# A change to a kernel

A Trainium2 kernel in raw Bass. Each change is traced through the code before it is run; then its result is given, and at the end why.

## The inputs

From the reference program:

~~~python
D_MODEL = 2048
BATCH = 1
SEQ = 256
DEPTH = 1
N_HEADS = 8
N_KV_HEADS = 2
HEAD_DIM = 128
ATTN_WIDTH = N_HEADS * HEAD_DIM
KV_WIDTH = N_KV_HEADS * HEAD_DIM
ROPE_THETA = 500000.0
ROPE_FRACTION = 4
IDX_HEADS = 16
IDX_DIM = 64
TOPK_MAX = 256
Q_BLOCK = 128
POOL_GROUPS = 4
POOL_WINDOWS = (2, 4, 8, 16)
POOL_WIDTH = D_MODEL - ATTN_WIDTH
POOL_GROUP_DIM = POOL_WIDTH // POOL_GROUPS
MIX_WIDTH = ATTN_WIDTH + POOL_WIDTH
N_EXPERT_GROUPS = 4
EXPERTS_PER_GROUP = 8
N_EXPERTS = N_EXPERT_GROUPS * EXPERTS_PER_GROUP
EXPERT_TOPK = 2
D_EXPERT = 512
NORM_EPS = 1e-6
PROJ_SPLITS = (ATTN_WIDTH, KV_WIDTH, KV_WIDTH, IDX_HEADS * IDX_DIM, IDX_DIM, IDX_HEADS, POOL_WIDTH)
PROJ_WIDTH = sum(PROJ_SPLITS)
DEPTH_2 = 2
BLOCK = 128
LRU_WIDTH = 1024
LRU_BLOCKS = 8
LRU_BLOCK_DIM = LRU_WIDTH // LRU_BLOCKS
CONV_WIDTH = 4
LRU_C = 8.0
SWA_Q_HEADS = 16
SWA_KV_HEADS = 2
SWA_HEAD_DIM = 64
SWA_GROUP = SWA_Q_HEADS // SWA_KV_HEADS
SWA_WIDTH = SWA_Q_HEADS * SWA_HEAD_DIM
WINDOW = 128
def setup_inputs(seed=0):
    out = dict(first_inputs(seed))
    for name, value in second_inputs(seed + 1).items():
        if name != "x":
            out[name + "_2"] = value
    return out
def setup_inputs(seed=0):
    import zlib
    import numpy as np
    out = dict(_drawn_inputs(seed))
    spreads = {}
    factors = {'norm1_g': 5.511,
     'q_norm_g': 8.0,
     'k_norm_g': 8.0,
     'pool_scale': 5.719,
     'norm2_g': 3.677,
     'l0_gate_x_b_2': 64.0,
     'l0_gate_a_b_2': 64.0,
     'l0_sinks_2': 7.796,
     'l1_q_norm_2': 8.0,
     'l1_kv_norm_2': 8.0,
     'l1_lambda_q1_2': 21.667,
     'l1_lambda_q2_2': 17.362,
     'l1_subln_2': 36.375,
     'l0_conv_b_2': 3.555}
    for name, (base, spread) in spreads.items():
        noise = np.random.default_rng([zlib.crc32(name.encode()), seed]).standard_normal(out[name].shape)
        drawn = base * np.exp(spread * noise) if base else spread * noise
        out[name] = __import__('jax').numpy.asarray(drawn.astype(out[name].dtype))
    for name, factor in factors.items():
        out[name] = (out[name] * factor).astype(out[name].dtype)
    return out
~~~

## The kernel

This version passes the check below. Parts that the changes do not touch are left out, as marked.

~~~python
from contextlib import ExitStack
import numpy as np
import concourse.bass as bass
from concourse import mybir
ALU = mybir.AluOpType
ACT = mybir.ActivationFunctionType
AX = mybir.AxisListType
F32 = mybir.dt.float32
F32R = mybir.dt.float32r
I32 = mybir.dt.int32
P = 128
D = 2048
S = 256
# ... lines 14 to 51 left out
def constants():
# ... lines 53 to 60 left out
    for n, (head, rd, theta) in enumerate(((128, 32, 500000.0), (64, 16, 500000.0), (64, 64, 10000.0))):
        half = rd // 2
# ... lines 63 to 92 left out
LAST_OUT = ("wc", KD - 1)
HEADS = {"wb": 4, "wc": 5}
SPARE = {("wb", 2): 0, ("wb", 3): 1, ("wc", 2): 0, ("wc", 3): 1, ("wc", 4): 2}
# ... lines 96 to 117 left out
class Order:
# ... lines 119 to 126 left out
        self.halves_of = {}
        self.keys = []
        self.lo_by = []
        self.last_use = {}
        self.acc = []
# ... lines 132 to 136 left out
    def add(self, engine, *step):
        assert step not in self.at[engine], step
        self.steps[engine].append(step)
        self.at[engine][step] = len(self.steps[engine])
# ... lines 141 to 152 left out
    def load(self, n=1, by="dve"):
        for key, h in self.ahead[:n]:
            q = len(self.halves)
            self.halves.append([])
            self.keys.append(key)
            self.halves_of.setdefault(key, []).append(q)
            for unit, part in sources(key, h):
                self.halves[q].append(len(self.pieces))
                self.piece(unit, part, 6 * P if key[0] == "uq" else HALF, by, "lo", q)
            self.add("act", "hi", q)
            self.add(by, "lo", q)
            self.lo_by.append(by)
        del self.ahead[:n]
# ... lines 166 to 184 left out
    def proj(self, x, halves=None, post=None, loads=1, between=None, first=0):
# ... lines 186 to 296 left out
def order_a():
# ... lines 298 to 321 left out
    def scale_first(g):
# ... lines 323 to 325 left out
        for c in range(4 * g, 4 * g + 4):
            o.add("dve", "hl", "x0", c)
    def modulate(g):
        for c in range(4 * g, 4 * g + 5):
# ... lines 330 to 332 left out
            if c > 4 * g:
                o.add("dve", "hl", "x", c - 1)
    o.will_split([("p", n) for n in range(8)])
    for g in range(4):
        b = ADA_FIRST[g]
        for q in range(4):
            if g == 3 and q == 0:
                o.load(2)
# ... lines 341 to 352 left out
            if (g, q) == (3, 1):
                first = o.halves_of["p", 0][0]
                o.add("pe", "part", ("p", 0), 0)
                o.last_use[first] = ("part", ("p", 0), 0)
# ... lines 357 to 363 left out
    o.load(3)
    left = [(b, q) for b in (*ADA_FIRST[4:], *range(8, 24)) for q in range(4)]
    owed = [0.95]
    def between(rate=ADA_RATE[1]):
# ... lines 368 to 372 left out
        while owed[0] >= 1 and left:
            owed[0] -= 1
            b, q = left.pop(0)
# ... lines 376 to 385 left out
    for n in range(8):
        o.proj(("p", n), between=shifts, first=int(n == 0))
# ... lines 388 to 390 left out
    def topk(qt, part):
        o.add("dve", "topk", qt, part)
    def index():
        i = idx.pop(0)
        o.add("pe", "idx", i)
        o.add("act", "evac", ("idx", i))
        o.add("dve", "idx", i)
    def halfway(x):
        calls = [0]
        def step():
# ... lines 401 to 403 left out
            if calls[0] == 1 and x[1]:
                index()
        return step if x[0] == "q" else (lambda: between(ADA_RATE[2])) if x[0] == "qi" else between
    for x, post in rest:
        o.proj(x, post=post, between=halfway(x))
        if x in pool_at:
            o.add("dve", "pool", *pool_at[x])
        if x in pmm_at:
            for dc in range(2):
                item = ("pmm", (pmm_at[x], dc))
                o.add("pe", *item)
                o.acc.append(item)
                o.add("act", "evac", item)
        if x[0] == "q" and x[1]:
            index()
# ... lines 419 to 421 left out
    ada(*left.pop(0))
    index()
    while len(left) % 4:
        ada(*left.pop(0))
    index()
# ... lines 427 to 431 left out
    for n in range(KD):
        o.proj(("wp", n), halves=[o.halves_of["wo", n][0]], post="res", between=after if 0 < n < 14 else None)
# ... lines 434 to 441 left out
        if n == 13:
            o.split_mix("wo", 0)
            while len(left) % 4 or 23 - len(left) // 4 < 19:
                if len(left) % 4 == 0:
                    ada_t(23 - len(left) // 4)
                ada(*left.pop(0))
# ... lines 448 to 454 left out
    o.misc.append(("ssum", "wo"))
    def last():
        between(ADA_RATE[4])
    for n in range(KD):
        o.proj(("wo", n), halves=[o.halves_of["wo", n][1]], post="res", between=last)
# ... lines 460 to 470 left out
    o.add("dve", "ssum", "wo")
    o.add("act", "sqrtn", "wo")
    o.add("dve", "logits")
    for tt in range(NT):
        for q in range(4):
            o.add("pe", "h2t", (tt, q))
            o.acc.append(("h2t", (tt, q)))
# ... lines 478 to 492 left out
def order_bc():
    o = Order()
    rest = [(name, n) for name, lo, hi in (("bs", 0, 4), ("lx", 0, 4), ("bq", 4, 8), ("lx", 4, 8), ("bs", 4, 8), ("lg", 0, 8))
            for n in range(lo, hi)]
    o.will_split([("bq", n) for n in range(4)] + [("bk",), ("bv",)] + rest)
    o.will_split_mix("wb")
    ahead = [("cq", n) for n in range(6)] + [("ckv", n) for n in range(4)] + [("kr", 0)]
    ahead += [(name, n) for name in ("dk", "dq") for n in range(8)]
    ahead += [("dv", n, h) for n in range(4) for h in range(2)]
    ahead += [(name, n) for name in ("dg", "mg") for n in range(8)]
    ahead += [("uq", 4), ("uq", 5), ("uq", 0), ("uq", 1), ("ukv", 0), ("ukv", 1)]
    ahead += [("uq", 2), ("uq", 3)]
# ... lines 505 to 541 stand in the diff
    def lru_gates(p):
        for n in (2 * p, 2 * p + 1):
            o.add("pe", "lgate", n)
            if n % 2:
                o.acc.append(("lgate", n))
            o.add("act", "evac", ("lgate", n))
# ... lines 548 to 556 left out
    gates = [("lx", 3), ("bq", 6), ("lx", 6), ("bs", 5)]
    for x in rest:
        o.proj(x)
        if x in starts:
            o.job(jobs.pop(0))
# ... lines 562 to 565 left out
        if x in gates:
            p = gates.index(x)
# ... lines 568 to 581 left out
    for n in range(KD):
        o.proj(("wb", n), post="res", first=int(n < HEADS["wb"]))
    o.misc.append(("ssum", "cq"))
    for n in range(6):
        o.proj(("cq", n))
        o.lagged.append((2, o.sum_squares, ("cq", n)))
        if n == 1:
            o.add("dve", "ssum", "wb")
            o.add("act", "sqrtn", "wb")
        if n == 2:
            o.add("dve", "rstd", "wb")
    o.drain()
    o.add("dve", "ssum", "cq")
    o.add("act", "sqrtn", "cq")
    o.misc.append(("ssum", "ckv"))
    for n in range(4):
        o.proj(("ckv", n))
# ... lines 599 to 602 left out
    o.add("dve", "ssum", "ckv")
    o.add("act", "sqrtn", "ckv")
    o.add("dve", "ckvn")
    o.misc.append(("rcol2",))
    o.proj(("kr", 0), post="r")
# ... lines 608 to 610 left out
    for x in [(name, n) for name in ("dk", "dq") for n in range(8)]:
        o.proj(x)
        if latent:
            z = latent.pop(0)
            o.add("act", "ch", *z)
            o.add("dve", "cl", *z)
    for n in range(4):
        o.proj(("dv", n))
# ... lines 619 to 628 left out
    for k, x in enumerate([(name, n) for name in ("dg", "mg") for n in range(8)]):
        o.proj(x)
        if k % 2 == 0:
            j = djobs.pop(0)
# ... lines 633 to 639 left out
    def q_up(u):
        for h, c in enumerate((2 * u, 2 * u + 1)):
            o.proj(("qn", c) if c < 8 else ("qr", c - 8), halves=[o.halves_of["uq", u][h]],
                   post=None if c < 8 else "r")
    def kv_up(u):
        for c in (2 * u, 2 * u + 1):
            o.proj(("kn", c), halves=[o.halves_of["ukv", u][0]], loads=c % 2)
        o.proj(("vm", u), halves=[o.halves_of["ukv", u][1]])
# ... lines 648 to 659 left out
    for c in range(4, 8):
        o.proj(("kn", c), halves=[o.halves_of["ukv", c // 2][0]], loads=c % 2)
    o.job(mjobs[2])
    for u in (2, 3):
        o.proj(("vm", u), halves=[o.halves_of["ukv", u][1]])
    o.job(mjobs[3])
    o.mix_head("wc", 0, 1)
    for n in range(KD):
        o.proj(("wc", n), post="res", first=int(n < HEADS["wc"]))
    o.drain()
    o.add("dve", "ssum", "wc")
    o.add("act", "sqrtn", "wc")
    o.add("dve", "rstd", "wc")
    o.add("pe", "rwide")
    for g in range(len(FINAL)):
        o.add("dve", "final", g)
    return o
def chunks_of(m):
# ... lines 678 to 683 stand in the diff
def arrivals(k, o):
    at, count, p = [], [0] * LAND[k], 0
    while p < len(o.pieces):
        slot = p % LAND[k]
        count[slot] += 1
        for _ in range(2 if paired(k, o, p) else 1):
# ... lines 690 to 693 left out
def program(nc, t):
    with ExitStack() as ctx:
        def sb(name, shape, dt=F32):
            return ctx.enter_context(nc.sbuf_tensor(name, shape, dt))
        def sem(name):
            return ctx.enter_context(nc.semaphore(name))
# ... lines 700 to 746 left out
        acc = [ctx.enter_context(nc.psum_tensor(f"acc{i}", [P, 512], F32)) for i in range(2)]
        psS = ctx.enter_context(nc.psum_tensor("psS", [P, 4, S], F32))
        psT = ctx.enter_context(nc.psum_tensor("psT", [P, NT, 4, P], F32))
        psO = ctx.enter_context(nc.psum_tensor("psO", [P, 4, P], F32))
        psM = ctx.enter_context(nc.psum_tensor("psM", [P, 512], F32))
        bankS = [psS[:, 0:2, :].rearrange("p a b -> p (a b)"), psS[:, 2:4, :].rearrange("p a b -> p (a b)")]
        bankT = [psT[:, n, :, :].rearrange("p a b -> p (a b)") for n in range(2)]
# ... lines 754 to 761 left out
        moe = {n: sem(n) for n in ("pick_ready", "g_full", "g_copied", "gt_full", "xg_ready", "w_used",
                                   "h_copied", "ht_full", "hs_ready", "silu_done", "at_ready", "oe_ready",
                                   "sct_full", "sct_copied", "scj_ready", "scw_ready", "y_full", "y_added",
# ... lines 765 to 789 left out
        rcol, rq = small[:, 202:204], small[:, 204:206]
# ... lines 791 to 821 left out
        def moe_out(m):
            a = chunks_of(m)[0]
            return X[:, a:a + 5:4, :]
# ... lines 825 to 855 left out
        def _(sp):
            sp.dma_start(col[:, :], t["cols"]).then_inc(table_in, 16)
            sp.dma_start(cst[:, 0:P], t["const"][:, 0:P]).then_inc(table_in, 16)
            def stream(k, o, src, tiles=None):
                for p, (u, lo, floats) in enumerate(o.pieces):
# ... lines 861 to 881 left out
                    if o.units[u] == ("wi", 0) and lo:
                        sp.wait_ge(done[0]["pe"], A.at["pe"][("proj", ("p", 7))])
# ... lines 884 to 887 left out
            for s in early + list(range(4, SLOTS)):
# ... lines 889 to 892 left out
                elif s == 4:
                    sp.wait_ge(done[0]["pe"], max(A.at["pe"][("proj", ("wo", KD - 1))], A.at["pe"][("adaT", 23)]))
# ... lines 895 to 909 left out
                sp.wait_ge(done[1]["dve"], BC.at["dve"][("final", g)])
                sp.dma_start(t["out"][:, c:c + n, :], W(MIX + c, n)).then_inc(out_done, 16)
            sp.wait_ge(out_done, 16 * len(FINAL))
        @block.tensor
        def _(pe):
            def needs(k, engine, o, *step):
# ... lines 916 to 921 stand in the diff
            OE = W(mOE, 2).rearrange("p a s -> p (a s)")
            SJ = W(mSJ, 4)
            SW = W(mSW).rearrange("p a s -> p (a s)").rearrange("p (t c) -> p t c", t=NT)
            H2 = W(mH2, 16).rearrange("p a s -> p (a s)").rearrange("p (t d) -> p t d", t=NT)
            def gather(i):
                pe.wait_ge(moe["pick_ready"], i + 1)
# ... lines 928 to 932 left out
            def gather_t(i):
                pe.wait_ge(moe["g_copied"], i + 1)
                for c in range(4):
                    mm = pe.transpose(bGT[:, P * c:P * c + P], GS[:, P * c:P * c + P], ident)
                mm.then_inc(moe["gt_full"], 1)
            def spread(i):
                pe.wait_ge(moe["scw_ready"], i + 1)
                pe.wait_ge(moe["g_copied"], i + 2)
# ... lines 941 to 949 stand in the diff
                pe.wait_ge(unit_in[k][slot], value)
                return land[k][:, p % LAND[k], :]
            def attention(k, o, kind, j, jobs):
                n = jobs.index(j)
                qt, nk = qt_of(j), keys_of(j)
                q = slice(P * qt, P * qt + P)
                if kind == "S":
# ... lines 957 to 966 left out
                    elif j[0] == "b":
                        _, g, hh, _ = j
                        for c in range(2):
                            for half in range(2):
                                r = slice(64 * half, 64 * half + 64)
                                mm = pe.matmul(psS[:, 2 * half + c, 0:nk], W(bQ + 4 * g + 2 * hh + c)[r, 0, q],
                                               W(bK + g)[r, 0, 0:nk], start=True, stop=True, tile_position=(64 * half, 0))
                    elif j[0] == "d":
                        needs(k, "act", o, "evac", ("dq", 2 * j[1] + 1))
                        needs(k, "pool", o, "rms", ("dk", 2 * j[1] + 1))
                        for c in range(2):
                            for half in range(2):
                                r = slice(64 * half, 64 * half + 64)
                                mm = pe.matmul(psS[:, 2 * half + c, 0:nk], W(cDQ + 2 * j[1] + c)[r, 0, q],
                                               W(cDK + 2 * j[1] + c)[r, 0, 0:nk], start=True, stop=True,
                                               tile_position=(64 * half, 0))
                    else:
                        needs(k, "act", o, "evac", ("kn", 4 * j[1] + 3))
                        needs(k, "dve", o, "rot", ("qr", 3))
                        for c in range(2):
                            for half in range(2):
                                h = 4 * j[1] + 2 * c + half
                                pe.matmul(psS[:, 2 * half + c, 0:nk], W(cQN + h)[:, 0, q], W(cKN + h)[:, 0, 0:nk],
                                          start=True, stop=False)
                            for half in range(2):
                                r = slice(64 * half, 64 * half + 64)
                                mm = pe.matmul(psS[:, 2 * half + c, 0:nk], W(cQR + 2 * j[1] + c)[r, 0, q],
                                               W(cKR)[r, 0, 0:nk], start=False, stop=True, tile_position=(64 * half, 0))
# ... lines 995 to 1021 left out
            def product(k, o, x, i, bank):
                name, n = x if len(x) > 1 else (x[0], 0)
                last = True
                if name in ("qn", "qr"):
                    c = n if name == "qn" else 8 + n
                    q, rows, cols, wide = o.halves_of["uq", c // 2][c % 2], range(6), slice(0, 6 * P), False
                elif name == "kn":
                    q, rows, cols, wide = o.halves_of["ukv", n // 2][0], range(6, 10), slice(512 * (n % 2), 512 * (n % 2) + 512), False
                elif name == "vm":
                    q, rows, cols, wide = o.halves_of["ukv", n][1], range(6, 10), slice(0, HALF), True
                elif name in ("wp", "wo"):
                    h = int(name == "wo")
                    q, rows, cols, wide = o.halves_of["wo", n][h], range(8 - 8 * h, 16 - 8 * h), slice(0, HALF), False
                elif name in PAIRS:
                    q, rows, cols, wide = o.halves_of[(*x, i // 2)][i % 2], range(4 * i, 4 * i + 4), slice(0, HALF), True
                    last = i == 3
                else:
                    q, rows, cols, wide = o.halves_of[x][i], range(8 * i, 8 * i + 8), slice(0, HALF), False
# ... lines 1040 to 1053 left out
                if x == ("bq", 0):
                    order = [c - rows[0] for m in range(4 * i, 4 * i + 4) for c in chunks_of(m)]
                terms = [(a, b, c, kk) for kk in order for a, b, c in ((wh, HH, 0), (wl, HH, 1), (wh, HL, 2))]
                normed = {("p", 0): "x0", ("k", 0): "x", ("bq", 0): "moe", ("cq", 0): "wb"}.get(x)
                for tt in range(NT if wide else 1):
                    for z, (w, h, term, kk) in enumerate(terms):
                        if normed and term == 0:
                            needs(k, "dve", o, "hl", normed, rows[kk])
# ... lines 1062 to 1066 left out
                        if wide:
                            mm = pe.matmul(bank[:, S * tt:S * tt + S], h[rows[kk]][:, P * tt:P * tt + P], w[:, kk, :],
                                           start=(z == 0 and i == 0 and tt == 0), stop=stop, skip_group_check=True)
                        else:
                            mm = pe.matmul(bank[:, 0:S], w[:, kk, :], h[rows[kk]], start=(z == 0 and i == 0), stop=stop)
                mm.then_inc(done[k]["pe"], 1)
            READ = {"adaT": "adaT", "wiT": "wi", "ssx": "ssx", "nrm": "nrm", "rot": "rot", "cum": "place", "ssum": "ssum", "rcol": "rcol", "dn": "dn", "bvT": "bvT", "qss": "qrms", "beforeT": "list", "rcol2": "rcol2"}
            FIRST_SS = (("wb", KD - 1), ("cq", 0), ("ckv", 0))
            LAST = {"cq": 5, "ckv": 3}
            def run(k, o):
# ... lines 1077 to 1079 left out
                def bank_of(step):
                    if step[1] in SPARE:
# ... lines 1082 to 1086 left out
                        return (*bankS, psM[:, :])[SPARE[step[1]]]
                    n = o.acc.index(step)
                    if n >= 2:
                        prev = o.acc[n - 2]
                        x = prev[1] if prev[0] == "proj" else prev
                        needs(k, evac_by(x), o, "evac", x)
                    return acc[n % 2]
                def misc_free(item):
                    n = o.misc.index(item)
# ... lines 1096 to 1098 left out
                for step in o.steps["pe"]:
# ... lines 1100 to 1103 left out
                    if what in ("proj", "part"):
                        x = step[1]
                        i = step[2] if what == "part" else {"v": 3, "dv": 3, "qn": 0, "qr": 0, "kn": 0, "vm": 0, "wp": 0, "wo": 0}.get(x[0], 1)
                        product(k, o, x, i, bank_of(("proj", x)))
                        continue
                    if what == "ada":
# ... lines 1110 to 1112 left out
                        bank = psM[:, :] if b in o.small_bank else bankO
# ... lines 1114 to 1120 left out
                        for c in range(4):
                            mm = pe.matmul(bank[CAP * c:CAP * c + CAP, :], cB[:, 4 * q + c, :], w[c // 2][:, c % 2, :],
                                           start=(q == 0), stop=(q == 3), tile_position=(0, CAP * c))
                    elif what == "adaT":
# ... lines 1125 to 1129 left out
                        bank = psM[:, :] if step[1] in o.small_bank else bankT[1]
                        for c in range(4):
                            mm = pe.transpose(bank[:, P * c:P * c + P], AD[:, P * c:P * c + P], ident)
# ... lines 1133 to 1147 left out
                    elif what == "shiftW":
                        needs(k, "dve", o, "cols")
                        needs(k, "dve", o, "soft", 3)
                        mm = pe.matmul(bankS[0][:, 0:36], ones[:, :], W(36)[:, 0, 0:36], start=True, stop=True)
                    elif what == "logit":
                        n = step[1]
                        if n == 0:
                            misc_free(("ssum", "wo"))
                        needs(k, "dve", o, "res", ("wo", n))
# ... lines 1157 to 1159 left out
                    elif what == "ss" and step[1][0] == "wo":
                        needs(k, "dve", o, "sqsum", step[1])
# ... lines 1162 to 1165 left out
                    elif what == "ss" and step[1][0] == "wc":
                        x = step[1]
                        first = x != LAST_OUT
                        if first:
                            misc_free(("ssum", "wc"))
                            needs(k, "dve", o, "sqsum", x)
# ... lines 1172 to 1175 left out
                        for tt in range(NT):
                            mm = pe.matmul(psM[:, tt:tt + 1], sq[:, P * tt:P * tt + P], ones[:, 0:1],
                                           start=(first and tt == 0), stop=not first, skip_group_check=True)
                    elif what == "rwide":
                        needs(k, "dve", o, "rstd", "wc")
                        for tt in range(NT):
                            mm = pe.matmul(psM[:, P * tt:P * tt + P], ones[:, :], W(dRT)[:, 0, P * tt:P * tt + P], start=True, stop=True)
                    elif what == "ss":
                        x = step[1]
                        if x in FIRST_SS:
                            misc_free(("ssum", x[0]))
                        sq = W((aSQ if k == 0 else dSQ) + x[1] % 2)[:, 0, :]
                        if x[0] in ("wo", "wb"):
                            needs(k, "dve", o, "sqsum", x)
                            sq = W(aSA if k == 0 else dSA)[:, 0, :]
                        else:
                            needs(k, "act", o, "evac", x)
                        mm = pe.matmul(psM[:, 0:S], ones[:, :], sq, start=(x in FIRST_SS), stop=(x[1] == LAST.get(x[0], KD - 1)))
                    elif what == "scat":
                        m = step[1]
                        if m == 0:
                            needs(k, "dve", o, "weigh_out")
# ... lines 1198 to 1206 stand in the diff
                            mm = pe.matmul(psM[:, 0:S], ones[:, :], squares(0)[:, S * half:S * half + S],
                                           start=(half == 0), stop=(half == 1))
                    elif what in ("rcol", "rcol2"):
                        misc_free(step)
                        needs(k, "dve", o, "rstd", "moe" if what == "rcol" else "wb")
                        RT = W(dRT)[:, 0, :]
# ... lines 1213 to 1218 left out
                    elif what == "nrm":
# ... lines 1220 to 1222 left out
                        mm = pe.matmul(psM[:, 0:S], ones[:, :], W(aSQ + nr.index(x) % 2)[:, 0, :], start=True, stop=True)
                    elif what == "rot":
                        x = step[1]
                        n = o.early.index(step) if step in o.early else None
# ... lines 1227 to 1238 left out
                        mm = pe.matmul((bankS[x[1] % 2] if x[0] == "qr" else psM if n is None else bankT[0])[:, 0:S], K(rot_of(x)), rot_chunk(x), start=True, stop=True)
                    elif what == "idx":
# ... lines 1241 to 1243 left out
                        i = idx.index(step[1])
# ... lines 1245 to 1247 left out
                        for half in range(2):
                            r = slice(64 * half, 64 * half + 64)
                            mm = pe.matmul(psS[:, 2 * half, 0:nk], W(aQI + c)[r, 0, P * qt:P * qt + P],
                                           W(aKI)[r, 0, 0:nk], start=True, stop=True, tile_position=(64 * half, 0))
# ... lines 1252 to 1259 left out
                    elif what == "pmm":
# ... lines 1261 to 1264 left out
                        bank = bank_of(step)
                        for c in range(2):
                            mm = pe.matmul(bank[:, 0:S], PW[:, g, c, P * dc:P * dc + P], pooled(g)[:, c, :],
# ... lines 1268 to 1277 left out
                    elif what == "keep_busy":
                        for _ in range(9):
                            mm = pe.matmul(bankS[1][:, 0:S], ones[:, :], X[:, 0, :], start=True, stop=True)
# ... lines 1281 to 1287 left out
                    elif what == "h2t":
                        tt, q = step[1]
                        bank = bank_of(step)
                        needs(k, "dve", o, "res", ("wo", KD - 1))
                        for c in range(4):
                            mm = pe.transpose(bank[:, P * c:P * c + P], X[:, 4 * q + c, P * tt:P * tt + P], ident)
                    elif what == "lgate":
# ... lines 1295 to 1298 left out
                        if n % 2:
                            bank = bank_of(step)
                        else:
                            bank = psM[:, :]
# ... lines 1303 to 1306 left out
                        for g in range(2):
                            mm = pe.matmul(bank[:, S * g:S * g + S], GW[:, g, n, :], W(bY + n)[:, 0, :],
# ... lines 1309 to 1322 left out
            with pe.Fori(0, tiles) as i:
                pe.wait_ge(moe["xg_ready"], i + 1)
                pe.wait_ge(moe["h_copied"], i * 2 + 1)
                for s in range(8):
                    pe.wait_ge(tile_in[s], i * 16 + 16)
                    for c in range(4):
                        k = 4 * (s % 4) + c
                        mm = pe.matmul(bH[s // 4][CAP * c:CAP * c + CAP, :], XG[:, k % 4, k // 4, :],
                                       ring[:, s, 512 * c:512 * c + 512], start=(s % 4 == 0), stop=(s % 4 == 3),
                                       tile_position=(0, CAP * c))
                    mm.then_inc(moe["w_used"], 1)
                    if s == 0:
# ... lines 1335 to 1341 stand in the diff
                pe.wait_ge(moe["at_ready"], i + 1)
                for b in range(2):
                    for c in range(4):
                        mm = pe.transpose(bHT[b][:, P * c:P * c + P], HS[:, b, P * c:P * c + P], ident)
                mm.then_inc(moe["ht_full"], 1)
                spread(i)
# ... lines 1348 to 1358 left out
        def _(act):
# ... lines 1360 to 1364 left out
            def run(k, o):
# ... lines 1366 to 1369 left out
                def needs(engine, *step):
                    act.wait_ge(done[k][engine], o.at[engine][step])
                def evac(x):
                    item = ("proj", x) if ("proj", x) in o.at["pe"] else (*x, 3) if x[0] == "ada" else x
                    bank = None if x[0] in ("ada", "idx") else (*bankS, psM[:, :])[SPARE[x]] if x in SPARE else psM if item not in o.acc else acc[o.acc.index(item) % 2]
# ... lines 1375 to 1380 left out
                    a = bank[:, 0:S] if bank is not None else None
# ... lines 1382 to 1388 left out
                    if name == "kw":
                        for half in range(2):
                            act.activation(W(aKR)[64 * half:64 * half + 64, 0, :], bank[0:64, 0:S], ACT.Copy)
# ... lines 1392 to 1398 left out
                    if name == "dv":
                        needs("dve", "rcol2")
                        for tt in range(NT):
                            ins = act.activation(V_c[:, tt, 2 * n:2 * n + 2, :],
                                                 bank[:, S * tt:S * tt + S].rearrange("p (g d) -> p g d", d=P),
                                                 ACT.Copy, scale=rcol[:, tt:tt + 1])
                        return ins
                    if name in ("v", "vm"):
                        v = V_a if name == "v" else V_c
                        return act.activation(v[:, :, 2 * n:2 * n + 2, :],
                                              bank[:, :].rearrange("p (k g d) -> p k g d", k=NT, d=P), ACT.Copy)
                    if name == "idx":
                        qt, c = n
                        i = idx.index(n)
# ... lines 1413 to 1421 left out
                    if name in ("wp", "wo", "wb", "wc"):
                        if n >= 2:
                            needs("dve", "res", (name, n - 2))
                        elif name == "wp":
                            needs("dve", "idx", idx[-1])
                        elif name == "wo":
                            needs("dve", "res", ("wp", n + KD - 2))
# ... lines 1429 to 1432 left out
                    if name == "h2t":
                        tt, q = n
                        H2 = W(mH2, 16).rearrange("p a s -> p (a s)").rearrange("p (t d) -> p t d", t=NT)
                        return act.activation(H2[:, tt, 512 * q:512 * q + 512], bank[:, :], ACT.Copy)
                    if name == "bq":
# ... lines 1438 to 1444 left out
                    if name in ("bs", "dg"):
                        if name == "dg" and n == 0:
                            needs("pe", "proj", ("wb", KD - 1))
# ... lines 1448 to 1450 left out
                    if name == "lgate":
# ... lines 1452 to 1454 left out
                        return act.activation(W(bGR + n % 2)[:, 0, :], bank[:, S:2 * S], ACT.Sigmoid, bias=C("ga_b", n, 1))
                    if name in ("cq", "ckv"):
                        if n >= 2:
                            needs("pe", "ss", (name, n - 2))
                        elif name == "cq":
                            needs("dve", "sqsum", ("wb", KD - 2 + n))
# ... lines 1461 to 1467 left out
                for step in o.steps["act"]:
# ... lines 1469 to 1480 left out
                    elif what == "hi":
                        q = step[1]
                        if q >= PARTS:
                            needs("pe", *o.last_use[q - PARTS])
# ... lines 1485 to 1490 left out
                    elif what == "hh":
# ... lines 1492 to 1499 left out
                        else:
                            needs("dve", "res", (name, 4 * (c // 8) + c % 4 if name == "moe" else c))
                            if name == "wb" and c == 0:
                                needs("pe", "proj", ("lg", 7))
                            ins = act.activation(HHs[k][:, c, :], X[:, c, :], ACT.Copy,
                                                 scale=C("gain0" if name == "moe" else "gain1", c, 1))
                    elif what == "sqm":
                        m = step[1]
                        needs("dve", "res", ("moe", m))
                        if m == 7:
                            act.activation(small[:, 201:202], ones[:, 0:1], ACT.Sqrt)
                        ins = act.activation(squares(m).rearrange("p (a s) -> p a s", s=S), moe_out(m), ACT.Square)
# ... lines 1512 to 1514 left out
                    elif what == "mh":
# ... lines 1516 to 1519 left out
                        else:
                            needs("pe", "proj", ("q", 7) if name == "wo" else ("mg", 7))
# ... lines 1522 to 1629 left out
            def copy_gather(i, first=False):
# ... lines 1631 to 1635 left out
                act.activation(GS, acc[0][:, :], ACT.Copy).then_inc(moe["g_copied"], 1)
# ... lines 1637 to 1639 left out
            with act.Fori(0, tiles) as i:
                for b in range(2):
# ... lines 1642 to 1644 left out
                    act.activation(HS[:, b, :], bankS[b], ACT.Copy).then_inc(moe["h_copied"], 1)
# ... lines 1646 to 1650 left out
                act.activation(ST, acc[0][:, 0:S], ACT.Copy).then_inc(moe["sct_copied"], 1)
# ... lines 1652 to 1654 left out
        def _(dve):
# ... lines 1656 to 1679 left out
            def run(k, o):
# ... lines 1681 to 1685 left out
                def needs(engine, *step):
                    dve.wait_ge(done[k][engine], o.at[engine][step])
# ... lines 1688 to 1741 left out
                def attention_out(j):
                    n, qt = jobs.index(j), qt_of(j)
# ... lines 1744 to 1747 left out
                    if j[0] == "b":
                        for half in range(2):
                            r = slice(64 * half, 64 * half + 64)
                            mix = W(MIX + 8 + 4 * j[1] + 2 * j[2], 2)[r, :, q]
                            ins = dve.tensor_tensor(mix, psO[r, 2 * half:2 * half + 2, :], mix, ALU.mult)
# ... lines 1753 to 1759 left out
                for step in o.steps["dve"]:
# ... lines 1761 to 1783 left out
                    elif what == "hl":
# ... lines 1785 to 1807 left out
                    elif what == "adaT":
# ... lines 1809 to 1811 left out
                        then(dve.tensor_reduce(a, (psM[:, :] if b in o.small_bank else bankT[1]).rearrange("p (c r m) -> p c r m", c=4, m=CAP)[:, :, :, 0],
# ... lines 1813 to 1825 left out
                    elif what == "shiftW":
                        needs("pe", "shiftW")
                        ins = dve.tensor_copy(shw, bankS[0][:, 0:36])
                    elif what == "bvT":
                        needs("pe", "bvT")
                        for tt in range(NT):
                            v = psM[:, P * tt:P * tt + P].rearrange("p (g d) -> p g d", g=2)
                            ins = dve.tensor_scalar(V_b[:, tt, :, :].rearrange("p g (r d) -> p g r d", r=2),
                                                    v[:, :, None, :].to_broadcast([P, 2, 2, 64]), rcol[:, tt:tt + 1], None, ALU.mult)
# ... lines 1835 to 1849 left out
                    elif what == "rot":
# ... lines 1851 to 1854 left out
                        if step in o.early and not o.early.index(step):
                            dve.wait_ge(rest_in, 16)
                        turned = bankS[x[1] % 2] if x[0] == "qr" else bankT[0] if step in o.early else psM
# ... lines 1858 to 1866 left out
                    elif what == "idx":
# ... lines 1868 to 1871 left out
                        for h in range(2):
                            at = 16 * qt + 2 * c + h
                            ins = dve.scalar_tensor_tensor(out=sc, in0=W(aRL + 2 * (idx.index(step[1]) % 2) + h)[:, 0, 0:nk],
# ... lines 1875 to 1877 left out
                    elif what == "topk":
                        _, qt, part = step
                        nk = P * (qt + 1)
                        wk, causal = W(aWK + qt)[:, 0, 0:nk], K("causal", S * qt, nk)
                        if part == 0:
                            then(dve.tensor_tensor(wk, W(aSC + qt)[:, 0, 0:nk], causal, ALU.add))
                        for r in range(2):
# ... lines 1885 to 1887 left out
                            if r == 0 or part == 3:
                                then(ins)
                        if part == 3:
# ... lines 1891 to 1899 left out
                    elif what == "pool":
                        _, g, part = step
# ... lines 1902 to 1904 left out
                        if part == 0:
# ... lines 1906 to 1924 left out
                        ins = softmax_head(step[1])
                    elif what == "scale":
                        ins = softmax_tail(step[1])
                    elif what == "out":
                        ins = attention_out(step[1])
                    elif what == "res":
# ... lines 1931 to 1937 stand in the diff
                            ins = dve.tensor_tensor(X[:, n, :], X[:, n, :], tm, ALU.add)
                    elif what == "sqsum":
                        x = step[1]
                        if x[0] == "moe":
                            needs("act", "sqm", x[1])
                            ins = dve.tensor_tensor(squares(0), squares(0), squares(x[1]), ALU.add)
# ... lines 1944 to 1947 left out
                    elif what == "ssum":
                        name = step[1]
                        width = {"cq": 768, "ckv": 512}.get(name, D)
                        needs("pe", *(("ssm",) if name == "moe" else ("ss", (name, width // P - 1))))
# ... lines 1952 to 1963 left out
                    elif what == "weigh_out":
                        dve.wait_ge(moe["w_used"], tiles * SLOTS + SLOTS)
                        ins = dve.tensor_tensor(OE, bankO, GB, ALU.mult)
# ... lines 1967 to 1970 left out
                    elif what in ("rcol", "rcol2"):
                        needs("pe", what)
                        dve.tensor_copy(rcol, psM[:, 0:2])
                        ins = dve.tensor_scalar(rq, psM[:, 0:2], 64 ** -0.5, None, ALU.mult)
                    elif what == "evac":
                        x = step[1]
                        name, n = x if len(x) > 1 else (x[0], 0)
                        needs("pe", "proj", x)
                        bank = acc[o.acc.index(("proj", x)) % 2]
                        if name == "p":
                            ins = dve.tensor_tensor(pooled(n // 2)[:, n % 2, :], bank[:, 0:S], RT, ALU.mult)
# ... lines 1982 to 1984 left out
                        if name == "wc":
                            ins = dve.tensor_tensor(X[:, n, :], X[:, n, :], bank[:, 0:S], ALU.add)
# ... lines 1987 to 1989 left out
                        for g in range(2):
                            r = slice(64 * g, 64 * g + 64)
                            for half in range(2):
                                ins = dve.tensor_tensor(W(bK + g)[64 * half:64 * half + 64, 0, :], bank[r, 0:S], RT[r, :], ALU.mult)
                    elif what == "rstd":
                        needs("act", "sqrtn", step[1])
# ... lines 1996 to 2015 left out
                    elif what in ("cqn", "ckvn"):
                        name = what[:-1]
                        needs("act", "sqrtn", name)
# ... lines 2019 to 2025 left out
                    elif what == "logits":
                        needs("act", "sqrtn", "wo")
# ... lines 2028 to 2080 left out
                    elif what == "clear" and step[1] == 0:
# ... lines 2082 to 2087 left out
                        dve.memset(SJ[:, 2:4, :], 0.0).then_inc(moe["y_added"], 2)
                        ins = dve.memset(SL1, 0.0)
                    elif what == "clear":
                        dve.memset(SJ[:, 0:2, :], 0.0).then_inc(moe["scj_ready"], 1)
# ... lines 2092 to 2177 left out
            OE = W(mOE, 2).rearrange("p a s -> p (a s)")
            ST = W(mST).rearrange("p a s -> p (a s)")
            XG = W(mXG, 2).rearrange("p a s -> p (a s)").rearrange("p (c n m) -> p c n m", c=4, m=CAP)
            SJ = W(mSJ, 4)
            SW = W(mSW).rearrange("p a s -> p (a s)").rearrange("p (t c) -> p t c", t=NT)
            ybank = [psM[:, :], acc[1][:, :]]
# ... lines 2184 to 2194 left out
            def add_out(m, i):
                dve.wait_ge(moe["y_full"], i * 8 + m + 1)
# ... lines 2197 to 2211 left out
            with dve.Fori(0, tiles) as i:
                dve.wait_ge(moe["w_used"], i * SLOTS + SLOTS)
                dve.tensor_tensor(OE, bankO, GB, ALU.mult).then_inc(moe["oe_ready"], 1)
# ... lines 2215 to 2237 left out
            def needs(engine, *step):
                pool.wait_ge(done[1][engine], BC.at[engine][step])
# ... lines 2240 to 2354 left out
~~~

## The check

Each version is built for the chip and then run in the instruction-level simulator with its race detector on. The run must end, and the outputs must be finite and agree with the reference within bounds. A version can fail by a data race, a semaphore race, a deadlock, NaN or inf, wrong values, a read of memory that it has not written, or a refusal by the build. The simulator fills memory that was never written with NaN and refuses most reads of bytes that still belong to an earlier tile.

## Change 1, to the kernel above

~~~diff
--- before.py
+++ after.py
@@ -505,37 +505,45 @@
     o.will_split(ahead)
     o.ahead += [(("ukv", n), h) for h in range(2) for n in (2, 3)]
     o.will_split_mix("wc")
-    o.load(4, by="pool")
+    o.load(3, by="pool")
     o.add("dve", "weigh_out")
     for m in range(8):
         o.add("pe", "scat", m)
         for c in chunks_of(m):
             o.add("act", "hh", "moe", c)
-    for m in range(8):
-        o.add("act", "sqm", m)
-    split = [c for m in range(8) for c in chunks_of(m)]
+        if m == 2:
+            o.load(1, by="pool")
     for m in range(8):
         o.add("dve", "res", ("moe", m))
-        if m > 1:
-            o.add("dve", "hl", "moe", split.pop(0))
-    for c in split:
+        if m:
+            for c in chunks_of(m - 1):
+                o.add("dve", "hl", "moe", c)
+    for c in chunks_of(7):
         o.add("dve", "hl", "moe", c)
     o.misc += [("ssum", "moe"), ("rcol",)]
-    for n in range(4):
-        o.proj(("bq", n))
+    for n in range(2):
+        o.add("pe", "part", ("bq", n), 0)
+        o.last_use[o.halves_of["bq", n][0]] = ("part", ("bq", n), 0)
         if n == 0:
-            for m in range(1, 8):
-                o.add("dve", "sqsum", ("moe", m))
-        if n == 1:
-            o.add("pe", "ssm")
-            o.add("dve", "ssum", "moe")
-            o.add("act", "sqrtn", "moe")
-        if n == 2:
-            o.add("dve", "rstd", "moe")
-        if n == 3:
-            o.add("pe", "rcol")
-            o.add("dve", "rcol")
+            o.load()
+    o.proj(("bq", 0), first=1)
+    o.proj(("bq", 1), first=1, loads=2)
+    for m in range(4):
+        o.add("act", "sqm", m)
+        if m:
+            o.add("dve", "sqsum", ("moe", m))
+    o.proj(("bq", 2))
+    for m in range(4, 8):
+        o.add("act", "sqm", m)
+        o.add("dve", "sqsum", ("moe", m))
+    o.proj(("bq", 3))
+    o.add("pe", "ssm")
+    o.add("dve", "ssum", "moe")
+    o.add("act", "sqrtn", "moe")
+    o.add("dve", "rstd", "moe")
     o.proj(("bk",))
+    o.add("pe", "rcol")
+    o.add("dve", "rcol")
     o.proj(("bv",))
     o.lagged.append((1, o.turn_values, ("bv",)))
     jobs = [("b", g, hh, qt) for g in range(2) for hh in range(2) for qt in range(2)]
@@ -678,6 +686,7 @@
     return (8 * (m // 4) + m % 4, 8 * (m // 4) + m % 4 + 4)
 A = order_a()
 BC = order_bc()
+SCATTERED = (0, 1, 2, 3, 4, 5, 0, 2)
 def paired(k, o, p):
     u, lo, _ = o.pieces[p]
     return k == 0 and o.units[u][0] == "ada" and lo == 0 and p % LAND[k] < LAND[k] - 1
@@ -916,6 +925,7 @@
                 pe.wait_ge(done[k][engine], o.at[engine][step])
             bG, bGT, bH, bHT, bW2, bY2 = acc[0][:, :], acc[1][:, :], bankS, bankT, bankO, psM[:, :]
             ybank = [bY2, bGT]
+            ybanks = [bY2, bGT, *bankS, *bankT]
             GS = W(mGS, 2).rearrange("p a s -> p (a s)")
             XG = W(mXG, 2).rearrange("p a s -> p (a s)").rearrange("p (c n m) -> p c n m", c=4, m=CAP)
             HS = W(mHS, 4).rearrange("p (b a) s -> p b (a s)", b=2)
@@ -941,9 +951,9 @@
                 for tt in range(NT):
                     mm = pe.transpose(bG[:, P * tt:P * tt + P], SW[:, tt, :], ident)
                 mm.then_inc(moe["sct_full"], 1)
-            def scatter(m):
+            def scatter(m, bank):
                 c, half = m % 4, m // 4
-                return pe.matmul(ybank[m % 2], OE[:, P * c:P * c + P], SJ[:, 2 * half:2 * half + 2, :],
+                return pe.matmul(bank, OE[:, P * c:P * c + P], SJ[:, 2 * half:2 * half + 2, :],
                                  start=True, stop=True)
             def landed(k, o, p):
                 slot, value = ARRIVAL[k][p]
@@ -1198,9 +1208,9 @@
                             pe.wait_ge(moe["scj_ready"], tiles + 1)
                             pe.wait_ge(moe["y_added"], tiles * 8 + 2)
                             pe.wait_ge(moe["xg_ready"], tiles + 1)
-                        if m > 1:
-                            needs(k, "dve", o, "res", ("moe", m - 2))
-                        mm = scatter(m)
+                        if m > 5:
+                            needs(k, "dve", o, "res", ("moe", SCATTERED.index(SCATTERED[m])))
+                        mm = scatter(m, ybanks[SCATTERED[m]])
                     elif what == "ssm":
                         needs(k, "dve", o, "sqsum", ("moe", 7))
                         for half in range(2):
@@ -1335,7 +1345,7 @@
                         pe.wait_ge(moe["oe_ready"], i + 1)
                         pe.wait_ge(moe["scj_ready"], i + 1)
                     pe.wait_ge(moe["y_added"], i * 8 + s + 1)
-                    scatter(s).then_inc(moe["y_full"], 1)
+                    scatter(s, ybank[s % 2]).then_inc(moe["y_full"], 1)
                 pe.wait_ge(moe["sct_copied"], i + 1)
                 gather(i + 1).then_inc(moe["g_full"], 1)
                 pe.wait_ge(moe["h_copied"], i * 2 + 3)
@@ -1931,7 +1941,8 @@
                         name, n = step[1]
                         if name == "moe":
                             needs("pe", "scat", n)
-                            ins = dve.tensor_tensor(moe_out(n), ybank[n % 2].rearrange("p (a s) -> p a s", a=2), moe_out(n), ALU.add)
+                            bank = (psM[:, :], acc[1][:, :], *bankS, *bankT)[SCATTERED[n]]
+                            ins = dve.tensor_tensor(moe_out(n), bank.rearrange("p (a s) -> p a s", a=2), moe_out(n), ALU.add)
                         else:
                             needs("act", "evac", step[1])
                             tm = W((aTM if k == 0 else dTM) + n % 2)[:, 0, :]
~~~

### Trace

1. Hunks in order.
   - `order_bc` start: `load(4)` becomes 3+1, with the last one after scat 2's `hh`. The `sqm` steps move later. `hl` comes in pairs, one `res` behind. The parts of bq 0 and bq 1 are emitted by hand, and ssm/ssum/sqrtn/rstd/rcol move later.
   - `SCATTERED` is a new table of 8 bank indices.
   - `ybanks` is a six-entry list: psM, acc[1], bankS[0..1], bankT[0..1].
   - `scatter(m, bank)` takes the bank as an argument.
   - The `scat` step gets a new wait and a new bank.
   - The Fori call passes `ybank[s % 2]`.
   - DVE `res` for moe reads the bank from the table.

2. Scatter banks, run by hand. m=0..5 go to psM, acc[1], bankS[0], bankS[1], bankT[0], bankT[1]. m=6 goes to psM and m=7 to bankS[0]. For m=6, `SCATTERED.index(0)` = 0, so PE waits res 0. For m=7, `SCATTERED.index(2)` = 2, so PE waits res 2. Those are the previous users of the two banks. DVE's tuple `(psM[:, :], acc[1][:, :], *bankS, *bankT)` has the same order, and `needs("pe", "scat", n)` precedes the read. The pair of sides agrees for every m.

3. Shapes. Each entry is [P, 512], one 2 KiB bank. The moving operand `SJ[:, 2 * half:2 * half + 2, :]` is 2×256 = 512 columns, which fits one bank as the Trainium skill's PSUM page requires. `bank.rearrange("p (a s) -> p a s", a=2)` is applied to flattened views, giving 2×256 to match `moe_out`. DVE takes one PSUM input and one SBUF input, which is legal. Each group is a single matmul with `start=True`, so stale has_written bits do not matter.

4. Were bankS and bankT free when the first new scatter hits them? scat 0 waits `y_added` ≥ tiles*8+2, which frees psM and acc[1], and `xg_ready`, which covers acc[1] as bGT. There is no new wait for bankS. Its MoE reader is `act.activation(HS[:, b, :], bankS[b], ...)` with `h_copied`. In the last trip PE waits `h_copied, i * 2 + 3` before the HS transposes into bHT, so those copies precede every later PE instruction. bankS closes there.

5. bankT as bHT: its readers build the activations, announced by `at_ready`. In trip i PE waits `at_ready` i+1 before overwriting bHT, so that semaphore marks the end of the reads. For the last tile the second product must consume those activations before bankO is complete. `weigh_out` waits `w_used` at `tiles * SLOTS + SLOTS`, and scat 0 needs `weigh_out`. The wait for the last `at_ready` is in the omitted lines after `spread(i)`, but the product cannot be correct without it. The silu read precedes the product through `silu_done` in the same chain. No failure shows.

6. Does part ("bq", 1) overwrite acc[1] while res 1 still reads it? `bank_of` gives acc index 0 to bq 0 and index 1 to bq 1, and `if n >= 2` adds no wait for either. PE first runs part ("bq", 0), where `normed` is "moe" and `needs(k, "dve", o, "hl", normed, rows[kk])` runs for rows 0..7. The first `hl` (chunk 0) is emitted after res 1, so acc[1] is read by then. PE's later part starts behind that wait. Closed.

7. Does part ("bq", 1) read unwritten HH/HL, as `normed` is None for it? Its rows 0..7 are the ones part ("bq", 0) already waited for. proj ("bq", 1), rows 8..15, follows proj ("bq", 0), which waits those rows. Closed by PE order behind the waits.

8. Bank reuse further on: psM holds scat 6 until res 6. `ssm` waits sqsum 7, later than res 7 on DVE. bankS and bankT are next used by attention jobs, after proj ("bq", 0) has waited `hl` of the chunks of 7, which follow res 7. Closed.

9. Load count. Taking one load per half as the default, the old code had 4 + 2 + 2 = 8 after bq 1. New: 3 + 1, then `o.load()` after part bq 0, 1 in proj bq 0, and `loads=2` in proj bq 1, total 8. Assuming a ring of four, half 4 needs `last_use[0]`, set by hand to part bq 0; half 5 needs proj bq 0; half 6 needs part bq 1, set by hand; half 7 needs proj bq 1. `halves_of["bq", 1][0]` exists, as four halves are loaded first. `first=1` skips part 0, as `("p", 0)` does in `order_a`.

10. Cycles. ACT runs hi 0..2, then `hh` for m=0..2, hi 3, the remaining `hh`, hi 4. `hh` needs res m, and res m needs scat m. scat 6 and 7 need res 0 and 2 only. DVE res m is followed by `hl` of m-1, whose `hh` needs only res m-1. hi 4 needs part bq 0, whose `hl` and halves are all earlier. Pool's lo 3 depends on hi 3 only. No cycle.

11. Statistics. sqm 0..3 precede sqsum 1..3, and sqm 4..7 precede sqsum 4..7; `needs("act", "sqm", x[1])` guards each. sqsum 1's wait for sqm 1 covers sqm 0, earlier in ACT's FIFO. ssm waits sqsum 7, then ssum, sqrtn and rstd follow in order. The bk evacuation multiplies by RT on DVE after `rstd` on that queue. PE `rcol` needs `rstd` and is emitted after bk; bvT is lagged behind bv, so DVE writes rcol first. misc order is still ssum moe, then rcol.

12. Does the later `sqm` meet anything stored in `squares`? X stays unchanged until wb's residual, so the inputs are good. The address of `squares` is left out. The evacuations of bq 2 and bq 3 now fall before `sqrtn` where they used to follow it, so an overlap with W(bQ+2..3) would race. The evacuations of bq 0 and 1 already ran beside the sums. The bq evacuation lines 1438 to 1444 are also left out, and a wait there on the statistics could now cycle. Neither is shown by a printed line.

13. `hl` now starts after res 1 rather than res 2, while scatters still read OE and SJ. Formerly chunk 0 was also written while later scatters were pending, so a wholesale overlap was already excluded. Chunk addresses are not printed.

14. Weighing: the riskiest new access is the scatter into bankS and bankT without its own wait. It is closed by `pe.wait_ge` on `h_copied` and by the `weigh_out` chain. The acc[1] overwrite by part ("bq", 1) closes through the `hl` wait. The remaining doubt is the unseen placement of `squares` and the bq evacuation. The forecast is a pass.

Verdict before the run: it passes the check (chance of passing: 77 in 100).

### Result

The version passed the check. It also gave the right result on a Trainium2 chip.

## Why change 1 passed

A near version failed with a data race:

~~~text
PsumBankConflict: PSUM bank conflict (core 0): DVE READ(acc1) and the earlier PE WRITE(acc1) both use PSUM bank 1, partitions 0-31, and nothing orders them: the earlier instruction is PE instruction #5439 and engine DVE is only synchronized with PE instructions through #5391.
Prior Instruction I-4980 :  PE Matmult out=[dt.float32@acc1_set:[[512, 128], [1, 256]]] in=[dt.float32r@HL1_56_set+1792:[[4096, 128], [1, 256]], dt.float32r@WH1_50_set+2944:[[4096, 128], [1, 128]]] start_tensor_calc=False stop_tensor_calc=False tile_size=(128, 128) tile_position=(0, 0)  update:S[pe_done1]++1
[cut]
~~~

From that version to this one:

~~~diff
--- before.py
+++ after.py
@@ -687,4 +687,5 @@
 A = order_a()
 BC = order_bc()
+SCATTERED = (0, 1, 2, 3, 4, 5, 0, 2)
 def paired(k, o, p):
     u, lo, _ = o.pieces[p]
@@ -951,7 +952,7 @@
                     mm = pe.transpose(bG[:, P * tt:P * tt + P], SW[:, tt, :], ident)
                 mm.then_inc(moe["sct_full"], 1)
-            def scatter(m, banks):
+            def scatter(m, bank):
                 c, half = m % 4, m // 4
-                return pe.matmul(banks[m % len(banks)], OE[:, P * c:P * c + P], SJ[:, 2 * half:2 * half + 2, :],
+                return pe.matmul(bank, OE[:, P * c:P * c + P], SJ[:, 2 * half:2 * half + 2, :],
                                  start=True, stop=True)
             def landed(k, o, p):
@@ -1208,7 +1209,7 @@
                             pe.wait_ge(moe["y_added"], tiles * 8 + 2)
                             pe.wait_ge(moe["xg_ready"], tiles + 1)
-                        if m >= len(ybanks):
-                            needs(k, "dve", o, "res", ("moe", m - len(ybanks)))
-                        mm = scatter(m, ybanks)
+                        if m > 5:
+                            needs(k, "dve", o, "res", ("moe", SCATTERED.index(SCATTERED[m])))
+                        mm = scatter(m, ybanks[SCATTERED[m]])
                     elif what == "ssm":
                         needs(k, "dve", o, "sqsum", ("moe", 7))
@@ -1345,5 +1346,5 @@
                         pe.wait_ge(moe["scj_ready"], i + 1)
                     pe.wait_ge(moe["y_added"], i * 8 + s + 1)
-                    scatter(s, ybank).then_inc(moe["y_full"], 1)
+                    scatter(s, ybank[s % 2]).then_inc(moe["y_full"], 1)
                 pe.wait_ge(moe["sct_copied"], i + 1)
                 gather(i + 1).then_inc(moe["g_full"], 1)
@@ -1941,5 +1942,5 @@
                         if name == "moe":
                             needs("pe", "scat", n)
-                            bank = (psM[:, :], acc[1][:, :], *bankS, *bankT)[n % 6]
+                            bank = (psM[:, :], acc[1][:, :], *bankS, *bankT)[SCATTERED[n]]
                             ins = dve.tensor_tensor(moe_out(n), bank.rearrange("p (a s) -> p a s", a=2), moe_out(n), ALU.add)
                         else:
~~~

The place that could break is `part ("bq", 1)`, which writes `acc[1]` while the last scatters are still being added. `bank_of` gives it index 1 with no wait, since `if n >= 2` skips it. Beyond the waits of scat 6 and scat 7, which reach `res 2` at most, its only protection is the `hl` waits in `part ("bq", 0)` before it, covering rows 0..7, the chunks of m=0..3. The last of those `hl` steps stands after `res 4`, so `res 5`, `res 6` and `res 7` may still be pending.

In `SCATTERED = (0, 1, 2, 3, 4, 5, 0, 2)` only m=1 uses `acc[1]`, and its reader `res 1` precedes every `hl`. m=7 goes to `bankS[0]`, m=6 to psM; neither is a target of the two parts.

The near version's `m % 6` put m=7 in `acc[1]`, read by `res 7`. The message likely pairs that read with the last matmul of `part ("bq", 1)`: HL offset 1792 is 7×256, row 7, with the stationary operand from WH. Each part has 8×3=24 matmuls, and 5439−5391=48, which fits scat 7 at #5391 followed by both parts. The rule is stated by the message and by the Trainium skill's PSUM page: two engines on one bank and quadrant need an order.

The trace in hindsight. The forecast was right. Step 6 decided it: `acc[1]`'s only scatter reader is `res 1`, before any `hl`; it did not say that `res 5` to `res 7` may still be pending then. Step 14 ranked `bankS` and `bankT` as riskiest, whereas the near run failed on `acc[1]`. Step 5 inferred the last `at_ready` wait from left-out lines; step 9 assumed a ring of four and one load per half; steps 12 and 13 left the placement of `squares`, the bq evacuation and the chunk addresses open. The pass shows that these doubts raise no fault in this run; the chip run gave the right result.

To carry over. When scratch results are spread over more PSUM banks and later matmuls are moved forward, take each bank's last reader and check that the waits of the next writer in that bank reach it, not just the first readers of the series.
